# A change to a kernel

A Trainium2 kernel in raw Bass. Each change is traced through the code before it is run; then its result is given, and at the end why.

## The inputs

From the reference program:

~~~python
D_MODEL = 2048
BATCH = 1
SEQ = 256
DEPTH = 2
CHUNK = 64
D_MIX = D_MODEL
N_MIXERS = 4
GROUP_W = D_MIX // N_MIXERS
LRU_HEADS = 4
LRU_BLOCK = GROUP_W // LRU_HEADS
LRU_CONV = 4
LRU_C = 8.0
SCONV_W = 3
GLA_HEADS = 4
GLA_DK = GROUP_W // (2 * GLA_HEADS)
GLA_DV = GROUP_W // GLA_HEADS
GLA_RANK = 16
GLA_TAU = 16.0
ATT_HEADS = 4
ATT_HD = GROUP_W // ATT_HEADS
ATT_PREV_CHUNKS = 8
ATT_BAND = ATT_PREV_CHUNKS + 1
REL_CLIP = 256
N_GROUPS = 4
EXPERTS_PER_GROUP = 4
N_EXPERTS = N_GROUPS * EXPERTS_PER_GROUP
TOP_K = 2
D_EXPERT = D_MODEL // 4
LN_EPS = 1e-5
RMS_EPS = 1e-6
DN_ALPHA = (2 * DEPTH) ** 0.25
DN_BETA = (8 * DEPTH) ** -0.25
IN_SPLITS = (GROUP_W, GROUP_W,
             GROUP_W, GROUP_W, GROUP_W,
             GLA_HEADS * GLA_DK, GLA_HEADS * GLA_DK, GROUP_W, GROUP_W, GLA_RANK,
             GROUP_W, GROUP_W, GROUP_W)
D_IN = sum(IN_SPLITS)
SPLIT_POINTS = tuple(int(p) for p in np.cumsum(IN_SPLITS)[:-1])
~~~

The reference program's inputs, by name, type and shape:

~~~text
x: float32 [1, 256, 2048]
ln0_g: float32 [2048]
ln0_b: float32 [2048]
w_in: float32 [2, 2048, 5648]
conv_a_w: float32 [2, 4, 512]
conv_a_b: float32 [2, 512]
lru_wa: float32 [2, 4, 128, 128]
lru_ba: float32 [2, 512]
lru_wx: float32 [2, 4, 128, 128]
lru_bx: float32 [2, 512]
lru_lam: float32 [2, 512]
conv_b_w: float32 [2, 3, 512]
gla_wa2: float32 [2, 16, 256]
gla_ba2: float32 [2, 256]
gla_norm_w: float32 [2, 512]
att_rel_bias: float32 [2, 4, 513]
w_out: float32 [2, 2048, 2048]
ln1_g: float32 [2, 2048]
ln1_b: float32 [2, 2048]
w_rg: float32 [2, 2048, 4]
b_rg: float32 [2, 4]
w_re: float32 [2, 2048, 16]
b_re: float32 [2, 16]
w_gate: float32 [2, 16, 2048, 512]
w_up: float32 [2, 16, 2048, 512]
w_down: float32 [2, 16, 512, 2048]
ln2_g: float32 [2, 2048]
ln2_b: float32 [2, 2048]
~~~

## The kernel

This version passes the check below. Parts that the changes do not touch are left out, as marked.

~~~python
from contextlib import ExitStack
import numpy as np
import concourse.bass as bass
from concourse import mybir
F32 = mybir.dt.float32
F32R = mybir.dt.float32r
I32 = mybir.dt.int32
U32 = mybir.dt.uint32
ALU = mybir.AluOpType
ACT = mybir.ActivationFunctionType
AX = mybir.AxisListType
P = 128
BLK = 64
KB = 256
SLOTS = 3
HALVES = 2 * SLOTS
BIG = 3.0e38
NEG = -1.0e30
W_IN = [("dq", 4112), ("dk", 4624), ("dv", 5136), ("cqk", 2560), ("cv", 3072), ("cg", 3584),
        ("ax", 0), ("ag", 512), ("bc", 1536), ("bh", 2048), ("bb", 1024)]
C_A = 4096
RANK = 16
ROWS = {"conv_a_w": (0, 16), "conv_a_b": (16, 4), "lru_ba": (20, 4), "lru_bx": (24, 4), "lru_lam": (28, 4),
        "conv_b_w": (32, 12), "gla_ba2": (44, 2), "gla_norm_w": (46, 4)}
NROWS = 50
class Signal:
    def __init__(self, sem, per_layer):
        self.sem, self.per_layer = sem, per_layer
    def at(self, layer, k):
        return layer * self.per_layer + k
def trunk(nc, x, ln0_g, ln0_b, w_in, conv_a_w, conv_a_b, lru_wa, lru_ba, lru_wx, lru_bx, lru_lam, conv_b_w,
          gla_wa2, gla_ba2, gla_norm_w, att_rel_bias, w_out, ln1_g, ln1_b, w_rg, b_rg, w_re, b_re,
          w_gate, w_up, w_down, ln2_g, ln2_b, out):
    _, T, D = x.shape
    L, E = w_gate.shape[0], w_gate.shape[1]
    F = w_gate.shape[3]
    KD = D // P
    KF = F // P
    NT = T // P
    CH = 64
    NC = T // CH
    HEADS = 4
    G = w_rg.shape[2]
    NR = G + E
    S = 2 * T
    SP_ = S + BLK
    N_IN = len(W_IN)
    N_OUT = D // 512
    FIRST_E = N_IN + N_OUT
    PER_SLOT = (FIRST_E + 3 * E) // SLOTS
    assert (FIRST_E + 3 * E) % SLOTS == 0 and FIRST_E % SLOTS == 0 and T == 256 and D == 2048 and F == 512
    ALPHA = float((2 * L) ** 0.25)
    LN_EPS, RMS_EPS = 1e-5, 1e-6
    LRU_C, TAU = 8.0, 16.0
    ctx = ExitStack()
    with ctx:
        def sb(name, shape, dt=F32):
            return ctx.enter_context(nc.sbuf_tensor(name, shape, dt))
        def semaphore(name):
            return ctx.enter_context(nc.semaphore(name))
        def signal(name, per_layer):
            return Signal(semaphore(name), per_layer)
        def next_address():
            return (nc.sbuf_base + 31) // 32 * 32
        ring_at = next_address()
        ring = sb("ring", [P, SLOTS, KD * 512])
        h = sb("h", [P, NT, D])
        arena_at = next_address()
        arena = sb("arena", [P, 88 * KB])
        def part(name, shape, at):
            return nc.alloc_sbuf_tensor_at(name, shape, F32R, offset=at)
        def area(kib, words):
            return arena[:, kib * KB:kib * KB + words]
        def unit(kib):
            return area(kib, 1024)
        def blocks(ap, n):
            return ap.rearrange("p (b t) -> p b t", b=n)
        hT = area(0, KD * T).rearrange("p (k t) -> p k t", k=KD)
        mixT = area(16, KD * T).rearrange("p (k t) -> p k t", k=KD)
        a_qT, a_kT, a_v, a_H = unit(32), unit(36), unit(40), unit(44)
        a_P = blocks(area(48, HEADS * 384), HEADS)
        a_PT = blocks(area(54, HEADS * 384), HEADS)
        c_qk, c_v, c_g = unit(60), unit(64), unit(68)
        c_bcum, c_t1 = area(72, 512), area(74, 512)
        c_qd, c_ki, c_ke = area(76, 512), area(78, 512), area(80, 512)
        c_aT, c_wa2 = area(82, T), area(83, 256)
        c_wca = area(84, KD * 32).rearrange("p (k r) -> p k r", k=KD)
        c_keT = area(86, 512).rearrange("p (t c) -> p t c", t=NT)
        c_scT = blocks(unit(32), 8)
        c_state = area(36, 3 * 256).rearrange("p (n b v) -> p n b v", n=3, b=2)
        c_sq, c_rs = unit(44), unit(48)
        r_x, r_g, r_u, r_r, r_i = unit(52), unit(56), unit(60), unit(40), unit(76)
        r_w = area(80, 1024).rearrange("p (m h j) -> p m h j", m=2, h=HEADS)
        r_t = unit(32)
        b_c, b_h, b_cv, b_p = unit(64), unit(68), unit(72), unit(36)
        ring_lo = part("ring_lo", [P, SLOTS, KD, 512], ring_at)
        mix_lo = part("mix_lo", [P, KD, T], arena_at + 16 * 1024)
        mix_hi = part("mix_hi", [P, KD, T], arena_at + 36 * 1024)
        w_hi = [part("w_hi_0", [P, 8, 512], arena_at), part("w_hi_1", [P, 8, 512], arena_at + 56 * 1024)]
        xgT = area(0, KD * SP_).rearrange("p (k s) -> p k s", k=KD)
        yT = area(36, KD * SP_).rearrange("p (k s) -> p k s", k=KD)
        ySort = area(0, 4 * D).rearrange("p (b n) -> p b n", b=4)
        hot = area(36, 2 * S).rearrange("p (t s) -> p t s", t=NT)
        hotw = area(40, 2 * S).rearrange("p (t s) -> p t s", t=NT)
        xe = area(72, KD * BLK).rearrange("p (k s) -> p k s", k=KD)
        hmid, sgate = area(76, 256), area(77, 256)
        hmT = area(82, 2 * P).rearrange("p (q n) -> p q n", q=2)
        yraw = area(83, 1024)
        pw = area(78, 4 * T).rearrange("p (b t) -> p b t", b=4)
        gb = area(56, 2 * D).rearrange("p (m n) -> p m n", m=2)
        par_rows = area(32, P)
        ident, ones, before, anti = sb("ident", [P, P]), sb("ones", [P, P]), sb("before", [P, P]), sb("anti", [P, P])
        causal = sb("causal", [P, P])
        lo_row, hi_row = sb("lo_row", [1, P]), sb("hi_row", [1, P])
# ... lines 115 to 131 left out
        def small(at, shape):
            n = int(np.prod(shape))
            ap = arena[:, 48 * KB + at:48 * KB + at + n]
            if len(shape) == 2:
                return ap.rearrange("p (a b) -> p a b", b=shape[1])
            return ap.rearrange("p (a b c) -> p a b c", b=shape[1], c=shape[2])
        lg = small(0, (NT, NR))
        gmax, rk, rkm, goh = small(64, (NT, 1)), small(72, (NT, 4)), small(80, (NT, 1)), small(88, (NT, 4))
# ... lines 140 to 143 left out
        M = small(192, (3, NT, 16))
# ... lines 145 to 149 left out
        ps = ctx.enter_context(nc.psum_tensor("ps", [P, 8, 512], F32))
        def banks(b, n):
            return ps[:, b:b + n, :].rearrange("p b n -> p (b n)")
        def slab(slot):
            return ring[:, slot, :].rearrange("p (k n) -> p k n", k=KD)
        def slab_down(slot):
            return ring[:, slot, :].rearrange("p (k n) -> p k n", k=KF)
        slab_loaded = [[semaphore(f"slab_loaded_{s}{i}") for i in range(2)] for s in range(SLOTS)]
        half_used = semaphore("half_used")
        x_loaded = [semaphore(f"x_loaded_{t}") for t in range(NT)]
        par_loaded, lnc_loaded, lnc0_loaded = semaphore("par_loaded"), semaphore("lnc_loaded"), semaphore("lnc0_loaded")
        small_loaded = signal("small_loaded", 16 * 6)
        pads_ready = semaphore("pads_ready")
        router_loaded = signal("router_loaded", 16 * 4)
        lru_loaded = signal("lru_loaded", 16 * 2)
        gb0_loaded = semaphore("gb0_loaded")
        gb1_loaded, gb2_loaded = signal("gb1_loaded", 32), signal("gb2_loaded", 32)
        stored = semaphore("stored")
        consts = semaphore("consts")
        par_T, par_ready = semaphore("par_T"), semaphore("par_ready")
        sp_in, sp_exp, cs_ready = semaphore("sp_in"), semaphore("sp_exp"), semaphore("cs_ready")
        var_ready, std_ready, xn_ready = (semaphore(n) for n in ("var_ready", "std_ready", "xn_ready"))
        xnT_done, hT_act, hT_dve = (semaphore(n) for n in ("xnT_done", "hT_act", "hT_dve"))
        h_ready = semaphore("h_ready")
        acc_full = signal("acc_full", 2 * (N_IN + N_OUT))
        z_evac = signal("z_evac", 2 * (N_IN - 1))
        res_add = signal("res_add", 2 * N_OUT)
        att_scores, att_max, att_exp, att_prob = (signal(n, 1) for n in ("att_scores", "att_max", "att_exp", "att_prob"))
        att_pT, att_pTs, att_o, att_done = (signal(n, 1) for n in ("att_pT", "att_pTs", "att_o", "att_done"))
        ca_done, ca_evac, la_done, la_abs, la_ln, bc_ready = (
            signal(n, 1) for n in ("ca_done", "ca_evac", "la_done", "la_abs", "la_ln", "bc_ready"))
        exps_ready, qk_ready, bl_ready, dec_ready = (signal(n, 1) for n in ("exps_ready", "qk_ready", "bl_ready", "dec_ready"))
        ke_T, ke_evac, gsc_done, gsc_evac = (signal(n, 1) for n in ("ke_T", "ke_evac", "gsc_done", "gsc_evac"))
        kv_done, state_ready, go_done, sq_ready, ms_done, ms_sqrt, gla_done = (
            signal(n, 1) for n in ("kv_done", "state_ready", "go_done", "sq_ready", "ms_done", "ms_sqrt", "gla_done"))
        u_ready, gates_done, sig_ready, at_ready, om_ready, mult_ready, lru_done, gates_free = (
            signal(n, 1) for n in ("u_ready", "gates_done", "sig_ready", "at_ready", "om_ready", "mult_ready",
                                   "lru_done", "gates_free"))
        mixb_ready = signal("mixb_ready", 2)
        mix_rounded, mix_split = signal("mix_rounded", 2), signal("mix_split", 2)
        w_rounded, w_split, w_used = (signal(n, 2 * N_OUT) for n in ("w_rounded", "w_split", "w_used"))
        lgp_done, lgp_ready = signal("lgp_done", 1), signal("lgp_ready", 1)
        fold_ready = semaphore("fold_ready")
        logits_done, ex_in, ex_ready, m_ready, ranks_done, tab_ready, hot_ready = (
            signal(n, 1) for n in ("logits_done", "ex_in", "ex_ready", "m_ready", "ranks_done", "tab_ready", "hot_ready"))
        pwT_done, pw_ready = (signal(n, 1) for n in ("pwT_done", "pw_ready"))
        cur_ready = semaphore("cur_ready")
        gath_done = signal("gath_done", KD)
        gath_act, gath_dve = signal("gath_act", KD // 2), signal("gath_dve", KD // 2)
        xe_ready, gu_done, sg_ready, hm_ready, hmT_done, hmT_ready, y_done, yraw_ready, yt_done, y_evac = (
            semaphore(n) for n in ("xe_ready", "gu_done", "sg_ready", "hm_ready", "hmT_done", "hmT_ready", "y_done",
                                   "yraw_ready", "yt_done", "y_evac"))
        yS_done = signal("yS_done", 16)
        yS_act, yS_dve = signal("yS_act", 8), signal("yS_dve", 8)
        sc_done, ffn_add = signal("sc_done", 2 * N_OUT), signal("ffn_add", 2 * N_OUT)
        block = ctx.enter_context(nc.Block())
        def expert_row(eng, row, e):
            hi = {0: S, 1: T // BLK, 2: 4096}[row]
            return eng.value_load(tabi[0:1, row, bass.ds(e, 1)], min_val=1 if row == 1 else 0, max_val=hi)
        def bank_order(head):
            return (head % 2) * 2 + head // 2
        def block_start(first, j):
            return nc.s_assert_within(first + j * BLK, 0, S, skip_runtime_bounds_check_because=
                                      "a block starts at or before its expert's last slot")
        @block.sync
        def _(sp_eng):
            eng = sp_eng
            def load(l, slab_index, slot, halves):
                eng.wait_ge(half_used, l * (2 * (FIRST_E + 3 * E)) + (2 * slab_index + 2))
                for i, (dst, src) in enumerate(halves):
                    eng.dma_start(dst, src()).then_inc(slab_loaded[slot][i], 16)
            for t in range(NT):
                eng.dma_start(h[:, t, :], x[0, t * P:t * P + P, :]).then_inc(x_loaded[t], 16)
            with eng.Fori(0, L) as l:
                for s, (_, c0) in enumerate(W_IN):
                    src = w_in[bass.ds(l, 1), :, c0:c0 + 512].rearrange("o (p k) n -> p (o k) n", k=KD)
                    eng.wait_ge(half_used, l * (2 * (FIRST_E + 3 * E)) + max(2 * s + 2, 4))
                    for i in (1, 0):
                        eng.dma_start(slab(s % SLOTS)[:, 8 * i:8 * i + 8, :], src[:, 8 * i:8 * i + 8, :]
                                      ).then_inc(slab_loaded[s % SLOTS][i], 16)
                for c in range(N_OUT):
                    s = N_IN + c
                    src = w_out[bass.ds(l, 1), :, c * 512:c * 512 + 512].rearrange("o (k p) n -> p (o k) n", p=P)
                    eng.wait_ge(half_used, l * (2 * (FIRST_E + 3 * E)) + (2 * s + 2))
                    for i in (1, 0):
                        eng.dma_start(slab(s % SLOTS)[:, 8 * i:8 * i + 8, :], src[:, 8 * i:8 * i + 8, :]
                                      ).then_inc(slab_loaded[s % SLOTS][i], 16)
                def load_expert(e, first):
                    before_it = l * (2 * (FIRST_E + 3 * E)) + 2 * (FIRST_E + 3 * e)
                    for i in range(2):
                        eng.wait_ge(half_used, before_it + (4 if first else 2 * i + 2))
                        for m, w in enumerate((w_gate, w_up)):
                            src = w.rearrange("l e d f -> (l e) d f")[bass.ds(l * E + e, 1)].rearrange(
                                "o (p k) n -> p (o k) n", k=KD)
                            eng.dma_start(slab(m)[:, 8 * i:8 * i + 8, :], src[:, 8 * i:8 * i + 8, :]
                                          ).then_inc(slab_loaded[m][i], 16)
                    src = w_down.rearrange("l e f d -> (l e) f d")[bass.ds(l * E + e, 1)].rearrange(
                        "o (k p) n -> p (o k) n", p=P)
# ... lines 248 to 250 left out
                with eng.Fori(1, E) as e:
                    load_expert(e, False)
            for t in range(NT):
                eng.wait_ge(h_ready, NT * 2 * L + t + 1)
# ... lines 255 to 289 left out
        def norm_T_dyn(eng, l, second):
            eng.wait_ge(var_ready, 2 * l + 2 + second)
            eng.activation(rstd[:, :, 0], rstd[:, :, 1], ACT.Sqrt).then_inc(std_ready, 1)
            for c in range(0, 8, 2):
                eng.wait_ge(xnT_done, (2 * l + 1 + second) * 8 + c + 1)
                for k in (2 * c, 2 * c + 1):
                    last = eng.activation(hT[:, k, :], ps[:, c, (k % 2) * T:(k % 2) * T + T], ACT.Identity,
                                          bias=cur_ln[:, second, 1, k:k + 1],
                                          scale=cur_ln[:, second, 0, k:k + 1])
                last.then_inc(hT_act, 1)
        @block.scalar
        def _(eng):
            for m, v in enumerate((ln0_g, ln0_b)):
                eng.dma_start(lnc[:, 0, m, :], v.rearrange("(p k) -> p k", k=KD)).then_inc(lnc0_loaded, 16)
            for l in range(L):
# ... lines 305 to 308 left out
                for name, ap in (("conv_a_b", conv_a_b), ("lru_ba", lru_ba), ("lru_bx", lru_bx), ("lru_lam", lru_lam),
                                 ("gla_ba2", gla_ba2), ("gla_norm_w", gla_norm_w)):
                    r0, n = ROWS[name]
                    eng.dma_start(par_rows[l * NROWS + r0:l * NROWS + r0 + n, :],
                                  ap[l].rearrange("(b c) -> b c", c=P)).then_inc(par_loaded, 16)
            for m, v in enumerate((ln0_g, ln0_b)):
                eng.dma_start(gb[:, m, :], v.rearrange("(o n) -> o n", o=1).to_broadcast([P, D])).then_inc(gb0_loaded, 16)
            eng.drain().then_inc(y_evac, 1)
# ... lines 317 to 319 left out
            for c in range(0, 8, 2):
                eng.wait_ge(xnT_done, c + 1)
                for k in (2 * c, 2 * c + 1):
                    last = eng.activation(hT[:, k, :], ps[:, c, (k % 2) * T:(k % 2) * T + T], ACT.Identity,
                                          bias=lnc[:, 0, 1, k:k + 1], scale=lnc[:, 0, 0, k:k + 1])
                last.then_inc(hT_act, 1)
            vectors = []
            for l in range(L):
                vectors += [(ln1_g[l], ln1_b[l]), (ln2_g[l], ln2_b[l])]
            for n, pair in enumerate(vectors):
                for m, v in enumerate(pair):
                    eng.dma_start(lnc[:, n + 1, m, :], v.rearrange("(p k) -> p k", k=KD)).then_inc(lnc_loaded, 16)
            eng.wait_ge(sp_in, 1)
            eng.activation(sp[:, 1, :], sp[:, 1, :], ACT.Exp).then_inc(sp_exp, 1)
            with eng.Fori(0, L) as l:
                eng.wait_ge(h_ready, (2 * l + 1) * NT)
                rb = att_rel_bias[bass.ds(l, 1)]
                src = bass.AP(tensor=rb.tensor, offset=rb.offset + P + 1,
                              ap=[[1, P], [att_rel_bias.shape[2], HEADS], [1, T]])
                eng.dma_start(blocks(a_H, HEADS), src).then_inc(small_loaded.sem, 16)
                eng.wait_ge(pads_ready, l + 1)
                for c in range(4):
                    eng.dma_start(c_wa2[32 * c:32 * c + RANK, :], gla_wa2[bass.ds(l, 1)].rearrange("o r c -> (o r) c")
                                  ).then_inc(small_loaded.sem, 16)
                eng.dma_start(c_wca[:, :, 0:RANK], w_in[bass.ds(l, 1), :, C_A:C_A + RANK].rearrange("o (p k) n -> p (o k) n", k=KD)
                              ).then_inc(small_loaded.sem, 16)
                dest = {"dq": a_qT, "dk": a_kT, "dv": a_v, "cqk": c_qk, "cv": c_v, "cg": c_g, "ax": r_x, "ag": r_g,
                        "bc": b_c, "bh": b_h}
                def evacuate(s, func=ACT.Copy, scale=1.0):
                    d = dest[W_IN[s][0]]
                    for i in range(2):
                        eng.wait_ge(acc_full.sem, acc_full.at(l, 2 * s + i + 1))
                        eng.activation(d[:, i * 512:i * 512 + 512], ps[:, i, :], func, scale=scale
                                       ).then_inc(z_evac.sem, 1)
                evacuate(0, scale=float(P) ** -0.5)
                evacuate(1)
                evacuate(2)
                evacuate(3)
                eng.wait_ge(att_max.sem, att_max.at(l, 1))
                for hd in range(HEADS):
                    eng.activation(a_P[:, hd, 0:P], ps[:, 2 + hd, 0:P], ACT.Exp, bias=nmax[:, 0, hd:hd + 1],
                                   accum_out=rsum[:, 0, hd:hd + 1])
                    last = eng.activation(a_P[:, hd, P:384], ps[:, 2 + hd, P:384], ACT.Exp, bias=nmax[:, 1, hd:hd + 1],
                                          accum_out=rsum[:, 1, hd:hd + 1])
                last.then_inc(att_exp.sem, 1)
                evacuate(4)
                eng.wait_ge(att_pT.sem, att_pT.at(l, 1))
                eng.activation(a_PT, ps[:, 2:6, 0:384], ACT.Copy).then_inc(att_pTs.sem, 1)
                eng.wait_ge(ca_done.sem, ca_done.at(l, 1))
                eng.activation(c_aT, ps[:, 6, 0:T], ACT.Copy).then_inc(ca_evac.sem, 1)
                evacuate(5, ACT.Silu)
                eng.wait_ge(att_o.sem, att_o.at(l, 1))
                eng.activation(mixT[:, 12:16, :].rearrange("p k t -> p (k t)"), banks(6, 2), ACT.Copy
                               ).then_inc(att_done.sem, 1)
                eng.wait_ge(la_abs.sem, la_abs.at(l, 1))
                eng.activation(c_t1, c_t1, ACT.Exp)
# ... lines 376 to 381 left out
                eng.activation(blast[:], c_bcum.rearrange("p (n c) -> p n c", c=CH)[:, :, CH - 1], ACT.Exp,
                               scale=1.0 / TAU).then_inc(exps_ready.sem, 1)
                evacuate(6)
                eng.wait_ge(ke_T.sem, ke_T.at(l, 1))
                eng.activation(c_keT.rearrange("p t c -> p (t c)"), ps[:, 3, :], ACT.Copy).then_inc(ke_evac.sem, 1)
                evacuate(7, ACT.Gelu_apprx_tanh)
                eng.wait_ge(go_done.sem, go_done.at(l, 1))
                eng.activation(c_sq, banks(4, 2), ACT.Square).then_inc(sq_ready.sem, 1)
                for m, w in enumerate((lru_wa, lru_wx)):
                    eng.dma_start(r_w[:, m, :, :], w[bass.ds(l, 1)].rearrange("o h i j -> i (o h) j")
                                  ).then_inc(lru_loaded.sem, 16)
# ... lines 393 to 395 left out
                eng.activation(c_rs, c_rs, ACT.Sqrt).then_inc(ms_sqrt.sem, 1)
                evacuate(8)
                eng.wait_ge(gla_done.sem, gla_done.at(l, 1))
                eng.wait_ge(cur_ready, l + 1)
                eng.wait_ge(gates_done.sem, gates_done.at(l, 1))
                for m, (dst, name) in enumerate(((r_r, "lru_ba"), (r_i, "lru_bx"))):
                    for b in range(4):
                        col = ROWS[name][0] + b
# ... lines 404 to 418 left out
                def round_w(c, i):
                    s = N_IN + c
                    eng.wait_ge(slab_loaded[s % SLOTS][i], 16 * (l * PER_SLOT + s // SLOTS + 1))
                    eng.activation(w_hi[i][:], slab(s % SLOTS)[:, 8 * i:8 * i + 8, :], ACT.Copy).then_inc(w_rounded.sem, 1)
                eng.wait_ge(lru_done.sem, lru_done.at(l, 1))
                eng.activation(mix_hi[:, 0:4, :], mixT[:, 0:4, :], ACT.Copy)
                eng.activation(mix_hi[:, 8:16, :], mixT[:, 8:16, :], ACT.Copy).then_inc(mix_rounded.sem, 1)
                round_w(0, 1)
                eng.wait_ge(mixb_ready.sem, mixb_ready.at(l, 2))
                eng.activation(mix_hi[:, 4:8, :], mixT[:, 4:8, :], ACT.Copy).then_inc(mix_rounded.sem, 1)
                round_w(0, 0)
                eng.dma_start(wr[:, :, 0:G], w_rg[bass.ds(l, 1)].rearrange("o (p k) g -> p (o k) g", k=KD)
# ... lines 431 to 443 left out
                eng.wait_ge(lgp_done.sem, lgp_done.at(l, 1))
                eng.activation(lgp, ps[:, 0, 0:T], ACT.Copy).then_inc(lgp_ready.sem, 1)
                eng.wait_ge(ex_in.sem, ex_in.at(l, 1))
                eng.activation(ex, ex, ACT.Exp).then_inc(ex_ready.sem, 1)
# ... lines 448 to 452 left out
                eng.wait_ge(pwT_done.sem, pwT_done.at(l, 1))
                eng.activation(pw.rearrange("p b t -> p (b t)"), banks(6, 2), ACT.Copy).then_inc(pw_ready.sem, 1)
                with eng.Fori(0, E) as e:
                    first, n, g0 = expert_row(eng, 0, e), expert_row(eng, 1, e), expert_row(eng, 2, e)
                    with eng.Fori(0, n) as j:
# ... lines 458 to 462 left out
                        eng.wait_ge(y_done, g0 + j + 1)
                        eng.activation(yraw, banks(2, 2), ACT.Copy).then_inc(yraw_ready, 1)
                        eng.wait_ge(yt_done, g0 + j + 1)
                        eng.wait_ge(h_ready, (2 * l + 2) * NT)
# ... lines 467 to 480 left out
        def _(eng):
            def turn(n):
                eng.wait_ge(xn_ready, (n + 1) * NT)
                for c in range(8):
                    for k in (2 * c, 2 * c + 1):
                        for t in range(NT):
                            o = (k % 2) * T + t * P
                            last = eng.transpose(ps[:, c, o:o + P], h[:, t, k:D:KD], ident[:])
                    last.then_inc(xnT_done, 1)
# ... lines 490 to 492 left out
            eng.transpose(ps[:, 0, 0:L * NROWS], par_rows[0:L * NROWS, :], ident[0:L * NROWS, 0:L * NROWS]
                          ).then_inc(par_T, 1)
            eng.drain().then_inc(half_used, HALVES)
            eng.wait_ge(par_ready, 1)
            turn(0)
            def project(l, s, token_major):
                slot = s % SLOTS
                w = slab(slot)
                n_load = l * PER_SLOT + s // SLOTS + 1
                eng.wait_ge(slab_loaded[slot][0], 16 * n_load)
                eng.wait_ge(slab_loaded[slot][1], 16 * n_load)
                for i in range(2):
                    if s >= 1:
                        eng.wait_ge(z_evac.sem, z_evac.at(l, 2 * (s - 1) + i + 1))
                    if token_major:
                        for k in range(KD):
                            last = eng.matmul(ps[:, i, :], hT[:, k, i * P:i * P + P], w[:, k, :],
                                              start=(k == 0), stop=(k == KD - 1))
                    else:
                        for b in (2 * i, 2 * i + 1):
                            for k in range(KD):
                                last = eng.matmul(ps[:, i, (b % 2) * T:(b % 2) * T + T], w[:, k, b * P:b * P + P],
                                                  hT[:, k, :], start=(k == 0), stop=(k == KD - 1))
                    last.then_inc(acc_full.sem, 1)
                return last
            def release():
                eng.drain().then_inc(half_used, 2)
            with eng.Fori(0, L) as l:
                eng.wait_ge(hT_act, (2 * l + 1) * 4)
                eng.wait_ge(hT_dve, (2 * l + 1) * 4)
                for s in range(4):
                    project(l, s, W_IN[s][0] == "dv")
                    release()
                eng.wait_ge(small_loaded.sem, small_loaded.at(l, 96))
                eng.wait_ge(z_evac.sem, z_evac.at(l, 4))
                qT, kT, band = blocks(a_qT, 4), blocks(a_kT, 4), blocks(a_H, 4)
                for hd in range(HEADS):
                    for t in range(NT):
                        for sbk in range(t + 1):
                            o = ps[:, 2 + hd, (t + sbk) * P:(t + sbk) * P + P]
                            eng.matmul(o, qT[:, hd, t * P:t * P + P], kT[:, hd, sbk * P:sbk * P + P], start=True, stop=False)
                            last = eng.matmul(o, band[:, hd, (t - sbk) * P:(t - sbk) * P + P], anti[:],
                                              start=False, stop=(sbk < t))
                            if sbk == t:
                                last = eng.matmul(o, lo_row[:], hi_row[:], start=False, stop=True)
                last.then_inc(att_scores.sem, 1)
                project(l, 4, True)
                release()
                eng.wait_ge(att_prob.sem, att_prob.at(l, 1))
                for hd in range(HEADS):
                    for c in range(3):
                        last = eng.transpose(ps[:, 2 + hd, c * P:c * P + P], a_P[:, hd, c * P:c * P + P], ident[:])
                last.then_inc(att_pT.sem, 1)
                for k in range(KD):
                    c = 32 * (k % 4)
                    last = eng.matmul(ps[c:c + 32, 6, 0:T], c_wca[:, k, :], hT[:, k, :], start=(k < 4), stop=(k >= KD - 4),
                                      tile_position=(0, c))
                last.then_inc(ca_done.sem, 1)
                project(l, 5, False)
                release()
                eng.wait_ge(att_pTs.sem, att_pTs.at(l, 1))
                eng.wait_ge(ca_evac.sem, ca_evac.at(l, 1))
                eng.wait_ge(z_evac.sem, z_evac.at(l, 6))
                v = blocks(a_v, NT)
                for hd in range(HEADS):
                    o = ps[:, 6 + hd // 2, (hd % 2) * T:(hd % 2) * T + T]
                    eng.matmul(o, v[:, 0, hd * P:hd * P + P], a_PT[:, hd, 0:T], start=True, stop=False)
                    last = eng.matmul(o[:, P:T], v[:, 1, hd * P:hd * P + P], a_PT[:, hd, T:384], start=False, stop=True)
                last.then_inc(att_o.sem, 1)
                for b in range(2):
                    last = eng.matmul(ps[:, 2, b * T:b * T + T], c_wa2[:, b * P:b * P + P], c_aT, start=True, stop=True)
                last.then_inc(la_done.sem, 1)
                project(l, 6, False)
                release()
                eng.wait_ge(qk_ready.sem, qk_ready.at(l, 1))
                for b in range(2):
# ... lines 569 to 580 left out
                last.then_inc(gsc_done.sem, 1)
                project(l, 7, False)
                release()
                eng.wait_ge(ke_evac.sem, ke_evac.at(l, 1))
# ... lines 585 to 630 left out
                for c in range(N_OUT):
                    s = N_IN + c
                    for n, i in enumerate((1, 0)):
# ... lines 634 to 636 left out
                        for t in range(NT):
# ... lines 638 to 644 left out
                            if n == 1:
                                last.then_inc(acc_full.sem, 1)
                        eng.drain().then_inc(w_used.sem, 1)
                        eng.drain().then_inc(half_used, 1)
                turn(2 * l + 1)
                eng.wait_ge(router_loaded.sem, router_loaded.at(l, 64))
                eng.wait_ge(hT_act, (2 * l + 2) * 4)
                eng.wait_ge(hT_dve, (2 * l + 2) * 4)
                for k in range(KD):
                    c = 32 * (k % 4)
# ... lines 655 to 667 left out
                eng.matmul(ps[:, 1, 32:48], ones[:], M[:, 2, 0, :], start=True, stop=False)
                eng.matmul(ps[:, 1, 32:48], ones[:], M[:, 2, 1, :], start=False, stop=True).then_inc(ranks_done.sem, 1)
                eng.wait_ge(hot_ready.sem, hot_ready.at(l, 1))
                for k in range(KD):
# ... lines 672 to 686 left out
                def expert_block(g, e, last_block):
                    n_load = l * PER_SLOT + FIRST_E // SLOTS + e + 1
                    eng.wait_ge(xe_ready, g + 1)
                    for i in range(2):
                        eng.wait_ge(slab_loaded[0][i], 16 * n_load)
                        eng.wait_ge(slab_loaded[1][i], 16 * n_load)
                        for k in range(8 * i, 8 * i + 8):
                            for c in range(2):
# ... lines 695 to 706 left out
                    for f in range(KF):
                        if f % 2 == 0:
                            eng.wait_ge(slab_loaded[2][f // 2], 16 * n_load)
                        for ch in range(4):
                            r0 = 64 * (ch % 2)
# ... lines 712 to 751 left out
        def _(eng):
            def tt(o, a, b, op):
                return eng.tensor_tensor(o, a, b, op)
            def ts(o, a, s1, s2, op0, op1=None):
                return eng.tensor_scalar(o, a, s1, s2, op0, op1) if op1 is not None else eng.tensor_scalar(o, a, s1, None, op0)
            def norm(n, gb, vectors_there=None):
# ... lines 758 to 765 left out
                for t in range(NT):
                    ts(h[:, t, :], h[:, t, :], mv[:, t, 0:1], rstd[:, t, 1:2], ALU.subtract, ALU.mult).then_inc(xn_ready, 1)
                if vectors_there:
                    eng.wait_ge(*vectors_there)
                for c in range(1, 8, 2):
                    eng.wait_ge(xnT_done, n * 8 + c + 1)
                    for k in (2 * c, 2 * c + 1):
                        g_, b_ = gb[:, 0, k:k + 1], gb[:, 1, k:k + 1]
                        last = ts(hT[:, k, :], ps[:, c, (k % 2) * T:(k % 2) * T + T], g_, b_, ALU.mult, ALU.add)
                    last.then_inc(hT_dve, 1)
            def affine_h(gb_loaded, value):
                eng.wait_ge(gb_loaded, value)
                for t in range(NT):
                    tt(h[:, t, :], h[:, t, :], gb[:, 0, :], ALU.mult)
                    eng.drain()
                    tt(h[:, t, :], h[:, t, :], gb[:, 1, :], ALU.add).then_inc(h_ready, 1)
            def column(l, name, i):
                return cur[:, ROWS[name][0] + i:ROWS[name][0] + i + 1]
# ... lines 784 to 812 left out
            tt(s3, s3, s1, ALU.mult)
            eng.drain()
            eng.scalar_tensor_tensor(s3, s3, 2.0, s0, ALU.mult, ALU.add)
            eng.drain()
            ts(cs[:], s3, LRU_C, None, ALU.mult)
            ts(csn[:], s3, -LRU_C, None, ALU.mult).then_inc(cs_ready, 1)
            eng.wait_ge(consts, 1)
            eng.tensor_reduce(fold[:], ident[:].rearrange("p (c n) -> p n c", c=4), AX.X, ALU.add).then_inc(fold_ready, 1)
            eng.wait_ge(lnc_loaded, 16 * 4 * L)
            eng.drain()
            with eng.Fori(0, L) as l:
                eng.memset(c_wa2, 0.0)
                eng.memset(c_wca[:, :, RANK:32], 0.0).then_inc(pads_ready, 1)
                eng.wait_ge(hT_act, (2 * l + 1) * 4)
                eng.tensor_copy(cur[:], par[:, bass.ds(l, 1), :].rearrange("p o r -> p (o r)"))
                eng.tensor_copy(cur_cs[:, 0, :], cs[:, bass.ds(l, 1), :].rearrange("p o r -> p (o r)"))
                eng.tensor_copy(cur_cs[:, 1, :], csn[:, bass.ds(l, 1), :].rearrange("p o r -> p (o r)"))
                eng.tensor_copy(cur_ln[:], lnc[:, bass.ds(2 * l + 1, 2), :, :]).then_inc(cur_ready, 1)
                eng.wait_ge(att_scores.sem, att_scores.at(l, 1))
                eng.tensor_reduce(nmax[:, 0, :], ps[:, 2:6, 0:P], AX.X, ALU.max, negate=True)
                eng.tensor_reduce(nmax[:, 1, :], ps[:, 2:6, P:384], AX.X, ALU.max, negate=True).then_inc(att_max.sem, 1)
                eng.wait_ge(att_exp.sem, att_exp.at(l, 1))
                eng.reciprocal(rsum[:], rsum[:])
                eng.drain()
                for hd in range(HEADS):
                    ts(a_P[:, hd, 0:P], a_P[:, hd, 0:P], rsum[:, 0, hd:hd + 1], None, ALU.mult)
                    last = ts(a_P[:, hd, P:384], a_P[:, hd, P:384], rsum[:, 1, hd:hd + 1], None, ALU.mult)
                last.then_inc(att_prob.sem, 1)
                eng.wait_ge(la_done.sem, la_done.at(l, 1))
                for b in range(2):
                    ts(c_bcum[:, b * T:b * T + T], ps[:, 2, b * T:b * T + T], column(l, "gla_ba2", b), None, ALU.add)
                eng.drain()
                eng.scalar_tensor_tensor(c_t1, c_bcum, -1.0, c_bcum, ALU.mult, ALU.min).then_inc(la_abs.sem, 1)
                eng.wait_ge(la_ln.sem, la_ln.at(l, 1))
                eng.scalar_tensor_tensor(c_t1, c_bcum, 0.0, c_t1, ALU.min, ALU.subtract)
                eng.drain()
                for i in range(8):
# ... lines 850 to 853 left out
                tt(c_t1.rearrange("p (n c) -> p n c", c=CH), bc3[:, :, CH - 1:CH].to_broadcast([P, 8, CH]), bc3,
                   ALU.subtract).then_inc(bc_ready.sem, 1)
                eng.wait_ge(exps_ready.sem, exps_ready.at(l, 1))
                eng.scalar_tensor_tensor(c_qd, c_qk[:, 0:512], 0.125, c_qd, ALU.mult, ALU.mult)
                tt(c_ki, c_ki, c_qk[:, 512:1024], ALU.mult)
                tt(c_ke, c_ke, c_qk[:, 512:1024], ALU.mult).then_inc(qk_ready.sem, 1)
                eng.drain()
                eng.wait_ge(z_evac.sem, z_evac.at(l, 14))
                u, xin = blocks(r_u, 4), blocks(r_x, 4)
                for b in range(4):
                    ts(u[:, b, :], xin[:, b, :], column(l, "conv_a_w", 12 + b), column(l, "conv_a_b", b), ALU.mult, ALU.add)
# ... lines 865 to 910 left out
                eng.scalar_tensor_tensor(r_t, r_t, 2.0, r_x, ALU.mult, ALU.mult).then_inc(om_ready.sem, 1)
                eng.wait_ge(z_evac.sem, z_evac.at(l, 20))
                tt(b_p, b_c, b_h, ALU.mult)
                eng.drain()
# ... lines 915 to 931 left out
                def rest_of_w(c, n, i):
                    s = N_IN + c
                    eng.wait_ge(w_rounded.sem, w_rounded.at(l, 2 * c + n + 1))
                    tt(ring_lo[:, s % SLOTS, 8 * i:8 * i + 8, :], slab(s % SLOTS)[:, 8 * i:8 * i + 8, :],
                       w_hi[i][:].bitcast(F32), ALU.subtract).then_inc(w_split.sem, 1)
                eng.wait_ge(mix_rounded.sem, mix_rounded.at(l, 1))
                tt(mix_lo[:, 0:4, :], mixT[:, 0:4, :], mix_hi[:, 0:4, :].bitcast(F32), ALU.subtract)
# ... lines 939 to 941 left out
                for i in range(2):
                    eng.wait_ge(acc_full.sem, acc_full.at(l, 21 + i))
                    tt(mixT[:, 4 + 2 * i:6 + 2 * i, :].rearrange("p k t -> p (k t)"), b_cv[:, i * 512:i * 512 + 512],
                       ps[:, i, :], ALU.mult).then_inc(mixb_ready.sem, 1)
# ... lines 946 to 950 left out
                for c in range(N_OUT):
                    if c + 1 < N_OUT:
                        rest_of_w(c + 1, 0, 1)
                    for t in range(NT):
                        eng.wait_ge(acc_full.sem, acc_full.at(l, 2 * (N_IN + c) + t + 1))
                        sl = h[:, t, c * 512:c * 512 + 512]
                        eng.scalar_tensor_tensor(sl, sl, ALPHA, ps[:, 2 + 2 * (c % 2) + t, :], ALU.mult, ALU.add
# ... lines 958 to 968 left out
                def first_of(dst, vals, top):
                    eng.tensor_reduce(top, vals, AX.X, ALU.max)
                    eng.drain()
                    tt(rk, vals, top.to_broadcast([P, NT, 4]), ALU.is_equal)
                    eng.drain()
                    tt(rk, rk, desc[:].rearrange("p (o n) -> p o n", o=1).to_broadcast([P, NT, 4]), ALU.mult)
                    eng.drain()
                    eng.tensor_reduce(rkm, rk, AX.X, ALU.max)
                    eng.drain()
                    tt(dst, rk, rkm.to_broadcast([P, NT, 4]), ALU.is_equal)
                    eng.drain()
# ... lines 980 to 990 left out
                first_of(oh[:, 1], eg, emax[:, 1])
                tt(ex[:, :, 4:5], emax[:, 1], emax[:, 0], ALU.subtract).then_inc(ex_in.sem, 1)
                for i in range(2):
                    for g in range(G):
# ... lines 995 to 1075 left out
_INS = ['x', 'ln0_g', 'ln0_b', 'w_in', 'conv_a_w', 'conv_a_b', 'lru_wa', 'lru_ba', 'lru_wx', 'lru_bx', 'lru_lam',
        'conv_b_w', 'gla_wa2', 'gla_ba2', 'gla_norm_w', 'att_rel_bias', 'w_out', 'ln1_g', 'ln1_b', 'w_rg', 'b_rg',
        'w_re', 'b_re', 'w_gate', 'w_up', 'w_down', 'ln2_g', 'ln2_b']
def kernel(**inputs):
# ... lines 1080 to 1085 left out
    for name in _INS:
        a = _np.ascontiguousarray(inputs[name])
        arrays[f"in_{name}_dram"] = a
        args.append(nc.dram_tensor(f"in_{name}_dram", a.shape, _mybir.dt.from_np(a.dtype), kind="ExternalInput").ap())
    args.append(nc.dram_tensor("out_0_dram", inputs["x"].shape, _mybir.dt.float32, kind="ExternalOutput").ap())
# ... lines 1091 to 1094 left out
~~~

## The check

Each version is built for the chip and then run in the instruction-level simulator with its race detector on. The run must end, and the outputs must be finite and agree with the reference within bounds. A version can fail by a data race, a semaphore race, a deadlock, NaN or inf, wrong values, a read of memory that it has not written, or a refusal by the build. The simulator fills memory that was never written with NaN and refuses most reads of bytes that still belong to an earlier tile.

## Change 1, to the kernel above

~~~diff
--- before.py
+++ after.py
@@ -19,6 +19,7 @@
 W_IN = [("dq", 4112), ("dk", 4624), ("dv", 5136), ("cqk", 2560), ("cv", 3072), ("cg", 3584),
         ("ax", 0), ("ag", 512), ("bc", 1536), ("bh", 2048), ("bb", 1024)]
 C_A = 4096
+SPLIT = (1, 2, 3)
 RANK = 16
 ROWS = {"conv_a_w": (0, 16), "conv_a_b": (16, 4), "lru_ba": (20, 4), "lru_bx": (24, 4), "lru_lam": (28, 4),
         "conv_b_w": (32, 12), "gla_ba2": (44, 2), "gla_norm_w": (46, 4)}
@@ -93,6 +94,9 @@
         r_w = area(80, 1024).rearrange("p (m h j) -> p m h j", m=2, h=HEADS)
         r_t = unit(32)
         b_c, b_h, b_cv, b_p = unit(64), unit(68), unit(72), unit(36)
+        hT_lo = part("hT_lo", [P, KD, T], arena_at + 16 * 1024)
+        hT_hi = part("hT_hi", [P, KD, T], arena_at + 48 * 1024)
+        wq_hi = [part(f"wq_hi_{i}", [P, 4, 512], arena_at + (64 + 8 * i) * 1024) for i in range(2)]
         ring_lo = part("ring_lo", [P, SLOTS, KD, 512], ring_at)
         mix_lo = part("mix_lo", [P, KD, T], arena_at + 16 * 1024)
         mix_hi = part("mix_hi", [P, KD, T], arena_at + 36 * 1024)
@@ -186,6 +190,8 @@
             signal(n, 1) for n in ("u_ready", "gates_done", "sig_ready", "at_ready", "om_ready", "mult_ready",
                                    "lru_done", "gates_free"))
         mixb_ready = signal("mixb_ready", 2)
+        hT_rounded, hT_split = signal("hT_rounded", 1), signal("hT_split", 1)
+        wq_rounded, wq_split, wq_used = (signal(n, 4 * len(SPLIT)) for n in ("wq_rounded", "wq_split", "wq_used"))
         mix_rounded, mix_split = signal("mix_rounded", 2), signal("mix_split", 2)
         w_rounded, w_split, w_used = (signal(n, 2 * N_OUT) for n in ("w_rounded", "w_split", "w_used"))
         lgp_done, lgp_ready = signal("lgp_done", 1), signal("lgp_ready", 1)
@@ -206,6 +212,11 @@
         def expert_row(eng, row, e):
             hi = {0: S, 1: T // BLK, 2: 4096}[row]
             return eng.value_load(tabi[0:1, row, bass.ds(e, 1)], min_val=1 if row == 1 else 0, max_val=hi)
+        def quarter(u):
+            k0 = (8, 12, 0, 4)[u % 4]
+            return SPLIT[u // 4], k0, k0 // 8
+        def split_banks(s):
+            return {1: (2, 3, 4, 5), 2: (0, 1), 3: (6, 7, 0, 1)}[s]
         def bank_order(head):
             return (head % 2) * 2 + head // 2
         def block_start(first, j):
@@ -351,10 +362,32 @@
                         eng.wait_ge(acc_full.sem, acc_full.at(l, 2 * s + i + 1))
                         eng.activation(d[:, i * 512:i * 512 + 512], ps[:, i, :], func, scale=scale
                                        ).then_inc(z_evac.sem, 1)
+                def evacuate_blocks(s):
+                    d, b = dest[W_IN[s][0]], split_banks(s)
+                    for i in range(2):
+                        eng.wait_ge(acc_full.sem, acc_full.at(l, 2 * s + i + 1))
+                        eng.activation(blocks(d[:, i * 512:i * 512 + 512], 2), ps[:, b[2 * i]:b[2 * i] + 2, 0:T], ACT.Copy
+                                       ).then_inc(z_evac.sem, 1)
+                def round_quarter(u):
+                    s, k0, i = quarter(u)
+                    if u >= 2:
+                        eng.wait_ge(wq_used.sem, wq_used.at(l, u - 1))
+                    eng.wait_ge(slab_loaded[s % SLOTS][i], 16 * (l * PER_SLOT + s // SLOTS + 1))
+                    eng.activation(wq_hi[u % 2][:], slab(s % SLOTS)[:, k0:k0 + 4, :], ACT.Copy).then_inc(wq_rounded.sem, 1)
+                eng.wait_ge(hT_dve, (2 * l + 1) * 4)
+                eng.activation(hT_hi[:], hT, ACT.Copy).then_inc(hT_rounded.sem, 1)
+                round_quarter(0)
+                round_quarter(1)
                 evacuate(0, scale=float(P) ** -0.5)
-                evacuate(1)
+                for u in range(2, 5):
+                    round_quarter(u)
+                evacuate_blocks(1)
+                for u in range(5, 9):
+                    round_quarter(u)
                 evacuate(2)
-                evacuate(3)
+                for u in range(9, 12):
+                    round_quarter(u)
+                evacuate_blocks(3)
                 eng.wait_ge(att_max.sem, att_max.at(l, 1))
                 for hd in range(HEADS):
                     eng.activation(a_P[:, hd, 0:P], ps[:, 2 + hd, 0:P], ACT.Exp, bias=nmax[:, 0, hd:hd + 1],
@@ -520,9 +553,32 @@
             with eng.Fori(0, L) as l:
                 eng.wait_ge(hT_act, (2 * l + 1) * 4)
                 eng.wait_ge(hT_dve, (2 * l + 1) * 4)
-                for s in range(4):
-                    project(l, s, W_IN[s][0] == "dv")
-                    release()
+                project(l, 0, False)
+                release()
+                eng.wait_ge(hT_split.sem, hT_split.at(l, 1))
+                for u in range(4 * len(SPLIT)):
+                    s, k0, half = quarter(u)
+                    b = split_banks(s)
+                    if s == 2 and u % 4 == 0:
+                        eng.wait_ge(z_evac.sem, z_evac.at(l, 2))
+                    eng.wait_ge(wq_split.sem, wq_split.at(l, u + 1))
+                    for o in range(len(b)):
+                        if s == 3 and u % 4 == 0 and o == 2:
+                            eng.wait_ge(z_evac.sem, z_evac.at(l, 6))
+                        for k in range(k0, k0 + 4):
+                            hi, lo = wq_hi[u % 2][:, k % 4, :], ring_lo[:, s % SLOTS, k, :]
+                            for j, (x_, w_) in enumerate(((hT_hi, hi), (hT_hi, lo), (hT_lo, hi))):
+                                first, last_k = k == 8 and j == 0, k == 7 and j == 2
+                                if s == 2:
+                                    last = eng.matmul(ps[:, b[o], :], x_[:, k, o * P:o * P + P], w_, start=first, stop=last_k)
+                                else:
+                                    last = eng.matmul(ps[:, b[o], 0:T], w_[:, o * P:o * P + P], x_[:, k, :],
+                                                      start=first, stop=last_k)
+                        if u % 4 == 3 and (s == 2 or o % 2 == 1):
+                            last.then_inc(acc_full.sem, 1)
+                    eng.drain().then_inc(wq_used.sem, 1)
+                    if u % 2 == 1:
+                        eng.drain().then_inc(half_used, 1)
                 eng.wait_ge(small_loaded.sem, small_loaded.at(l, 96))
                 eng.wait_ge(z_evac.sem, z_evac.at(l, 4))
                 qT, kT, band = blocks(a_qT, 4), blocks(a_kT, 4), blocks(a_H, 4)
@@ -536,6 +592,7 @@
                             if sbk == t:
                                 last = eng.matmul(o, lo_row[:], hi_row[:], start=False, stop=True)
                 last.then_inc(att_scores.sem, 1)
+                eng.wait_ge(z_evac.sem, z_evac.at(l, 8))
                 project(l, 4, True)
                 release()
                 eng.wait_ge(att_prob.sem, att_prob.at(l, 1))
@@ -828,6 +885,13 @@
                 eng.tensor_copy(cur_cs[:, 0, :], cs[:, bass.ds(l, 1), :].rearrange("p o r -> p (o r)"))
                 eng.tensor_copy(cur_cs[:, 1, :], csn[:, bass.ds(l, 1), :].rearrange("p o r -> p (o r)"))
                 eng.tensor_copy(cur_ln[:], lnc[:, bass.ds(2 * l + 1, 2), :, :]).then_inc(cur_ready, 1)
+                eng.wait_ge(hT_rounded.sem, hT_rounded.at(l, 1))
+                tt(hT_lo[:], hT, hT_hi[:].bitcast(F32), ALU.subtract).then_inc(hT_split.sem, 1)
+                for u in range(4 * len(SPLIT)):
+                    s, k0, i = quarter(u)
+                    eng.wait_ge(wq_rounded.sem, wq_rounded.at(l, u + 1))
+                    tt(ring_lo[:, s % SLOTS, k0:k0 + 4, :], slab(s % SLOTS)[:, k0:k0 + 4, :],
+                       wq_hi[u % 2][:].bitcast(F32), ALU.subtract).then_inc(wq_split.sem, 1)
                 eng.wait_ge(att_scores.sem, att_scores.at(l, 1))
                 eng.tensor_reduce(nmax[:, 0, :], ps[:, 2:6, 0:P], AX.X, ALU.max, negate=True)
                 eng.tensor_reduce(nmax[:, 1, :], ps[:, 2:6, P:384], AX.X, ALU.max, negate=True).then_inc(att_max.sem, 1)
~~~

### Trace

1. The hunks in order.
 - `SPLIT = (1, 2, 3)` names dk, dv and cqk.
 - Three views enter the arena: `hT_lo` at 16-32 KiB, `hT_hi` at 48-64, and `wq_hi` at 64-72 and 72-80, all F32R.
 - Five semaphores are new: `hT_rounded`, `hT_split` (1 per layer), and `wq_rounded`, `wq_split`, `wq_used` (12 per layer).
 - `quarter` and `split_banks` are index helpers.
 - ScalarE gains a wait on `hT_dve`, one rounding of hT, 12 rounded quarters, and block evacuations for s=1 and s=3.
 - TensorE keeps `project` for s=0 and runs s=1..3 as three-term products in banks 2-5, then 0-1, then 6,7,0,1.
 - TensorE also waits for `z_evac` 8 before `project(l, 4, True)`.
 - VectorE subtracts to form `hT_lo` and twelve `ring_lo` quarters.

2. Sizes. `[P, KD, T]` is 16·256·4 = 16 KiB. `[P, 4, 512]` is 8 KiB. The last view ends at 80 of 88 KiB. About 110 semaphores become about 115, of the 256 on the core, of which some are reserved. Both are closed.

3. Do the new views land on bytes still in use from before the layer? `gb` covers 56-72, under `hT_hi` and `wq_hi[0]`. VectorE reads it in `affine_h`, whose last op increments `h_ready`, and ScalarE begins the layer with `eng.wait_ge(h_ready, (2 * l + 1) * NT)`. `xe`, `pw` and `ySort` are TensorE operands of the previous FFN. Their products feed the residual that the norm consumes, and TensorE's transposes for that norm come afterwards on an in-order queue. `hT_dve` at (2l+1)·4 follows those transposes. Closed.

4. Do later writers hit the views too early? `evacuate_blocks(3)` writes `c_qk` at 60-64, which is `hT_hi` k=12..15. Its first half waits for acc_full 7, given at u=11, o=1, while o=2,3 still read `hT_hi`. Those reads are k=4..7, bytes 52-56 KiB. k=12..15 were last read at u=9, and matmuls complete in program order. No clash. `evacuate(4)` writes `c_v` at 64-68 only after slab 4's matmuls. `mixT[:, 12:16]` waits for `att_o`. `a_P` waits for `att_max`, behind the scores. `a_kT` and `a_v` at 36-44 and `a_H` at 44-48 touch no view.

5. Quarter indices. u=0..3 give k0 = 8, 12, 0, 4 with halves 1, 1, 0, 0. `k % 4` gives 0..3 in every quarter. A group starts at k=8, j=0 in u%4==0 and stops at k=7, j=2 in u%4==3. Each o owns a whole bank, so `first_mm` clearing the bank harms no other open group.

6. `wq_hi` reuse. u=2 waits for `wq_used` 1, meaning u=0 is finished; u=11 waits for 10, meaning u=9 is finished. TensorE had waited for `wq_split` u+1, so VectorE's read of the same buffer is also past. `tt(ring_lo..., slab...)` is elementwise in place, after ScalarE's read through `wq_rounded`.

7. Can the three engines stall? ScalarE rounds 0 and 1, then waits for acc_full 1, 2 from `project(l, 0, False)`, which needs nothing new. Rounds 2, 3, 4 need `wq_used` 1, 2, 3; TensorE reaches them with `wq_split` 1..3. acc_full 3, 4 come at u=3, whose split is ready. u=4 wants z_evac 2, already given. Rounds 5..8 need up to `wq_used` 7, that is u=6. acc_full 5, 6 come at u=7, and round 7 is behind ScalarE. u=8 wants z_evac 6 at o=2, and ScalarE gives it before round 9, which needs only u=7. Round 10 needs u=8. acc_full 7, 8 come at u=11. No cycle.

8. Slab loads. The load of s=3 into slot 0 waits for half_used 8: 6 initial plus 2 from the first release. Each split slab gives 1 at each odd u, so 2 per slab as before. The sync queue waits for the full 2s+2, so the order of halves is immaterial. ScalarE waits on `slab_loaded[s % SLOTS][i]` at 16·(l·PER_SLOT + s//3 + 1); the next increment is gated by release.

9. Banks. s=1 in 2-5 starts after hT_act and hT_dve, so the transposes there are read. s=2 in 0,1 waits for z_evac 2. s=3 uses 6,7 while `evacuate(2)` reads 0,1, and enters 0,1 after z_evac 6. Scores take 2-5 after z_evac 4. `project(l, 4)` takes 0,1 after z_evac 8, and c_a in bank 6 follows. During u=11, ScalarE reads banks 6,7 while TensorE writes 0,1; during u=3 it reads 2,3 against 4,5. The Trainium skill's PSUM page demands separation by bank and quadrant, and it holds.

10. Values. Blocks 0..3 go to `d` at 256-column steps, as before. For dv, `x_[:, k, o*P:...]` gives tokens by 512 columns into bank o. hi·hi + hi·lo + lo·hi drops only lo·lo. Operand dtypes are F32R on both sides with fp32 PSUM, and moving sizes are 256 and 512. Sound.

11. Same-engine read after write on ScalarE: the activation into `hT_hi` reads even-bank parts of hT that ScalarE itself wrote. Does a wait cover them? `hT_dve` covers VectorE's parts only. At l=0 the ScalarE Exp that increments `sp_exp` lies behind those writes, and VectorE's later `pads_ready` returns to ScalarE, provided VectorE waits for `sp_exp` in the part left out. At l=1, `pads_ready` comes before VectorE's `hT_act` wait, so it does not cover the writes. ScalarE's tail after the second norm is left out. The queue is strict FIFO, and two full `affine_h` passes separate writer and reader. The stale reads in the Trainium skill's VectorE page concern back-to-back instructions. This is open on paper, not shown as a fault.

12. VectorE's own hT writes are covered: ScalarE waited for `hT_dve` before `hT_rounded`. ScalarE's parts are covered for VectorE by `eng.wait_ge(hT_act, (2 * l + 1) * 4)`. VectorE's later read of `cur` still has the drain after `reciprocal`.

13. Weighing. No certain fault was met. The riskiest new access is `c_qk` written over `hT_hi`, closed by the 8, 12, 0, 4 order with acc_full 7. The remaining doubt is step 11, a possible data race at layer 1. The forecast is a pass.

Verdict before the run: it passes the check (chance of passing: 70 in 100).

### Result

The version failed with a data race.

~~~text
RaceCondition: Single-core race (core 0)
READ(arena) without proper synchronization with prior op WRITE(arena) which is Activation instruction #246, but this READ is only synchronized with Activation instructions through #245.
Prior Instruction I-957 : ACT Activation wait:S[xnT_done]>=R[Activation_tmp_954] out=[dt.float32@arena_set:[[22528, 128], [1, 256]]] in=[dt.float32@ps_set:[[4096, 128], [1, 256]], dt.float32@cur_ln_set+48:[[64, 128], [1, 1]], dt.float32@cur_ln_set+32:[[64, 128], [1, 1]], 0] func=ActivationFunctionType.Identity 
Current Instruction I-484 : ACT Activation wait:S[hT_dve]>=R[Activation_tmp_481] out=[dt.float32r@hT_hi_50_set:[[4096, 128], [1, 4096]]] in=[dt.float32@arena_set:[[22528, 128], [1, 4096]], 0, 1, 0] func=ActivationFunctionType.Copy  update:S[hT_rounded]++1
~~~

## Trying a fix

Step 11 found it. READ I-484 writes `hT_hi` and waits only for `hT_dve`; WRITE I-957 is the likely `norm_T_dyn` activation into `hT`, ScalarE's #246, with coverage ending at #245. ScalarE's copy must wait for its own `hT_act` count, as TensorE and VectorE already do.

~~~diff
--- before.py
+++ after.py
@@ -376,4 +376,5 @@
                     eng.activation(wq_hi[u % 2][:], slab(s % SLOTS)[:, k0:k0 + 4, :], ACT.Copy).then_inc(wq_rounded.sem, 1)
                 eng.wait_ge(hT_dve, (2 * l + 1) * 4)
+                eng.wait_ge(hT_act, (2 * l + 1) * 4)
                 eng.activation(hT_hi[:], hT, ACT.Copy).then_inc(hT_rounded.sem, 1)
                 round_quarter(0)
~~~

ScalarE gives four `hT_act` increments per turn, so (2l+1)·4 is complete after turn 2l, before this point in its own stream. The wait can neither stall nor meet an early increment, since the next ones follow it. It covers all even-bank writes, and `hT_dve` covers the odd ones. No space or count changes. What remains is a later race in the split that this first message hid; the buffer reuse, bank and slab orders recounted from the printed lines show none. Chance of passing: 87 in 100.

The patched version passed the check.

The run confirms that one added `hT_act` wait ends the reported race and that no other race in the split stops the run; the patched version was not run on a chip. The patch cures the fault: it orders ScalarE's copy after ScalarE's own writes of `hT`, keeps the whole change, and gives up only a start of the copy before those writes finish.

## Why change 1 failed

The rule is the message's: a read must be synchronized with the write before it, even on one engine. The Trainium skill's VectorE page agrees that same-engine program order does not make a read after write safe, and its measured stale reads include a ScalarE case. Before the change the matmuls that read `hT` stood on TensorE, behind its `hT_act` wait. Those stale reads are between consecutive instructions; here other ScalarE work and waits intervene, so stale data on a chip is unclear and not run.

The trace in hindsight. Step 11 found the exact pair and left it "open on paper, not shown as a fault", on a wrong ground: "The queue is strict FIFO, and two full `affine_h` passes separate writer and reader." Distance in time was taken for an ordering, though the checker needs one that synchronization supplies. The printed code showed the gap: the new wait names `hT_dve` alone, the `h_ready` wait comes from VectorE, and no printed VectorE wait on `hT_act` that follows this norm's last ScalarE write stands before its `h_ready` increments. The lines left out supply none either, for the message ends the coverage at #245, just before the reported write. The step had already observed that `pads_ready` precedes VectorE's `hT_act` wait. Step 13 then repeated "a possible data race at layer 1", yet the forecast was a pass.

Step 11 also reads as though `affine_h` ran twice in between; one pass with NT = 2 tiles follows a norm. Step 3 used TensorE's queue order for the reads of the old FFN areas, but closed it with the `hT_dve` wait, which follows the later transposes through `xnT_done`; no run reported a race there. The patched version keeps those lines and passed.

To carry over. When a change makes an engine read a buffer that the same engine wrote earlier, look for a drain or a wait that covers that engine's own last write; queue order or elapsed work does not supply it, and a wait on another engine's semaphore does so only where that engine was already ordered after those writes before its increment.
